# Transformer block with differential attention, short convolution, spatial gating and windowed attention

A Trainium2 kernel in Tile, and a series of changes to it. Each change is traced through the code, then its result is given.

The kernel computes a transformer block for 512 tokens of width 1024: differential attention beside a gated convolution, a per-layer embedding gate, a spatial gating unit, and sliding-window attention with sinks. Weights stream through three "raw" slots; `wsplit` divides each one into a rounded high part (ScalarE) and a remainder (VectorE), and `mm3` adds three products of such parts into a PSUM bank. Generators evacuate the banks, and the `Flow` model decides, by estimated engine times, at which point between matmuls each generator issues its next instructions. Most intermediate tiles share the 81 "r" slots of `ring`, and weights needed over two passes are placed there through `KEPT`. Data dependencies and slot reuse are tracked per tile by the framework, which sets the semaphores.

## The inputs

The reference program's inputs, by name, type and shape:

~~~text
x: float32 [1, 512, 1024]
p: float32 [1, 1, 512, 256]
pre_norm_gain: float32 [1, 1024]
w_in: float32 [1, 1024, 4096]
lambda_q1: float32 [1, 64]
lambda_k1: float32 [1, 64]
lambda_q2: float32 [1, 64]
lambda_k2: float32 [1, 64]
subln_gain: float32 [1, 128]
conv_w: float32 [1, 3, 512]
w_out: float32 [1, 1024, 1024]
post_norm_gain: float32 [1, 1024]
w_ple_proj: float32 [1, 256, 1024]
ple_norm_gain: float32 [1, 1024]
w_ple_gate: float32 [1, 1024, 1024]
a_w_in_2: float32 [1, 1024, 6144]
a_ln_g_2: float32 [1, 2048]
a_ln_b_2: float32 [1, 2048]
a_w_s_2: float32 [1, 8, 128, 128]
a_b_s_2: float32 [1, 8, 128]
a_w_out_2: float32 [1, 2048, 1024]
a_pre_g_2: float32 [1, 1024]
a_post_g_2: float32 [1, 1024]
kv_norm_g_2: float32 [1024]
w_k_2: float32 [1024, 256]
w_v_2: float32 [1024, 256]
b_w_in_2: float32 [1, 1024, 2048]
b_sinks_2: float32 [1, 16]
b_w_out_2: float32 [1, 1024, 1024]
b_pre_g_2: float32 [1, 1024]
b_post_g_2: float32 [1, 1024]
~~~

## The kernel

This version passes the check below.

~~~python
import heapq
import math
from contextlib import ExitStack
import concourse.bass as bass
import concourse.tile as tile
from concourse import mybir
from concourse.masks import make_identity
from concourse._compat import with_exitstack
F32 = mybir.dt.float32
F32R = mybir.dt.float32r
AF = mybir.ActivationFunctionType
ALU = mybir.AluOpType
AX = mybir.AxisListType
PSUM = bass.MemoryType.PSUM
P = 128
T = 512
NT = T // P
KD = 8
EPS = 1e-6
SUBLN_EPS = 1e-5
NEG = -1e30
RING = 81
WRAW = 3
WHL = 3
AHEAD_RAW = 5
AHEAD_HL = 2
LAG_S = 2
F_HALF = 6
POOL_NORM = True
POOL_RES = (2, 3, 4, 5, 6, 7)
HB_WAIT = 1000
POOL_ST6 = True
DENSE_B = (0, 1, 2, 3, 4, 8, 5, 9, 6, 10, 7, 11, 12, 13, 14, 15)
ORDER_B = tuple((pr, b) for pr in range(2) for b in range(4))
WPOOL = (0, 0)
AHEAD_END = 1
H_START = 8000
LAM_AT = 30000
SPLIT = False, False
LAT = 130.0
LAT = 130.0
PACE_A, PACE_B, PACE_LN, PACE_H = 5000, 5000, 8000, 7000
WARM = 10
V_PRE, V_POST, V_PLE, V_APRE, V_APOST, V_KV, V_BPRE = (8 * i for i in range(7))
V_LNG, V_LNB = 56, 72
V_SUB = 88
V_CONV = 89
NVEC = 101
H_NSL, H_ISL, H_QSC = 0, 16, 32
NCST = 40
HALF = (slice(0, 256), slice(256, 512))
SLOPE_A = [2.0 ** (-8 * (h + 1) / 4) for h in range(4)]
SLOPE_B = [2.0 ** (-8.0 * (h + 1) / 16) for h in range(16)]
R_SINK = 0
R_LAM = 16
NROW = 16 + 256
KEPT = [("a_w_out", i) for i in range(8 + 2 * (F_HALF - 4), 16)] + [("w_kv", i) for i in range(4)]
SEQ = (
    [("w_in", i) for i in (0, 1, 2, 3, 4, 5, 8, 9, 10, 11, 6, 7, 12, 13, 14, 15)]
    + [("w_in", 16 + 4 * part + h) for h in range(4) for part in range(4)]
    + [("w_out", i) for i in range(8)]
    + [("w_ple", i) for i in range(2)]
    + [("w_gate", i) for i in range(8)]
    + [("a_w_in", i) for i in range(16)]
    + [("a_w_in", 16 + 16 * z + f) for f in range(16) for z in range(2)]
    + [("a_w_out", i) for i in range(16)]
    + [("w_kv", i) for i in range(4)]
    + [("b_w_in", i) for i in DENSE_B]
    + [("b_w_out", i) for i in (*range(8), *range(8))]
)
KEPT = {i for i, w in enumerate(SEQ) if w in KEPT} | set(range(len(SEQ) - 2, len(SEQ)))
class Flow:
    def __init__(self):
        self.eng = dict(pe=0.0, dve=0.0, act=0.0, pool=0.0, dma=0.0)
        self.ready = {}
        self.heap, self.conds = [], []
        self.seq = 0
    @property
    def t(self):
        return self.eng["pe"]
    def at(self, aps):
        return max((self.ready.get(a.tensor.name, 0.0) + LAT for a in aps), default=0.0)
    def op(self, engine, cost, out, ins, after=0.0):
        end = max(self.eng[engine], self.at(ins), after) + cost
        self.eng[engine] = end
        for o in out:
            self.ready[o.tensor.name] = end
    def spawn(self, gen):
        self.seq += 1
        self._step(gen, self.seq)
    def _step(self, gen, seq):
        try:
            w = next(gen)
        except StopIteration:
            return
        if callable(w):
            self.conds.append((w, seq, gen))
        else:
            at = self.t + w if isinstance(w, (int, float)) else self.at(w)
            heapq.heappush(self.heap, (at, seq, gen))
    def _poll(self):
        again = True
        while again:
            again = False
            for c in list(self.conds):
                if c[0]():
                    self.conds.remove(c)
                    self._step(c[2], c[1])
                    again = True
    def tick(self):
        while self.heap and self.heap[0][0] <= self.t:
            _, seq, gen = heapq.heappop(self.heap)
            self._step(gen, seq)
        self._poll()
    def until(self, cond):
        self._poll()
        while not cond():
            at, seq, gen = heapq.heappop(self.heap)
            self.eng["pe"] = max(self.t, at)
            self._step(gen, seq)
            self._poll()
    def drain(self):
        self.until(lambda: not self.heap and not self.conds)
@with_exitstack
def block(ctx: ExitStack, tc: tile.TileContext, xT, pT, w_in, w_out, w_ple, w_gate, a_w_in, a_w_out,
          w_kv, b_w_in, b_w_out, vecs, rows, bs_rows, gp_rows, csts, w_sT, tri, tabA, tabB, out):
    nc = tc.nc
    drams = dict(w_in=w_in, w_out=w_out, w_ple=w_ple, w_gate=w_gate, a_w_in=a_w_in, a_w_out=a_w_out,
                 w_kv=w_kv, b_w_in=b_w_in, b_w_out=b_w_out)
    const = ctx.enter_context(tc.tile_pool(name="const", bufs=1))
    ring = ctx.enter_context(tc.tile_pool(name="ring", bufs=RING))
    wraw = ctx.enter_context(tc.tile_pool(name="wraw", bufs=WRAW))
    whl = ctx.enter_context(tc.tile_pool(name="whl", bufs=WHL))
    small = ctx.enter_context(tc.tile_pool(name="small", bufs=6))
    psum = ctx.enter_context(tc.tile_pool(name="psum", bufs=8, space=PSUM))
    F = Flow()
    uid = [0]
    def nm(s):
        uid[0] += 1
        return f"{s}_{uid[0]}"
    def rt(name, dt=F32):
        return ring.tile([P, T], dt, tag="r", name=nm(name))
    def rt2(name):
        return rt(name + "h", F32R), rt(name + "l", F32R)
    def pst(name):
        return psum.tile([P, T], F32, tag="ps", name=nm(name))
    def sm(name, n):
        return small.tile([P, n], F32, tag=f"s{n}", name=nm(name))
    def size(a):
        return math.prod(a.shape[1:])
    def is_ap(*args):
        return [a for a in args if not isinstance(a, (int, float, type(None)))]
    def act(o, a, func, bias=0.0, scale=1.0, accum_out=None, after=0.0):
        nc.scalar.activation(o, a, func, bias=bias, scale=scale, accum_out=accum_out)
        ex = is_ap(bias, scale, accum_out)
        F.op("act", 80 + 0.84 * size(o) + 93 * len(ex), [o] + is_ap(accum_out), [a] + is_ap(bias, scale), after)
    def stt(o, a, sc, b, op0, op1):
        nc.vector.scalar_tensor_tensor(o, a, sc, b, op0, op1)
        F.op("dve", 70 + 1.04 * size(o) + 65 * len(is_ap(sc)), [o], [a, b] + is_ap(sc))
    def tt(o, a, b, op, after=0.0):
        nc.vector.tensor_tensor(o, a, b, op)
        F.op("dve", 70 + 1.04 * size(o), [o], [a, b], after)
    def ptt(o, a, b, op):
        nc.gpsimd.tensor_tensor(o, a, b, op)
        F.op("pool", 700 if op == ALU.pow else 100 + 2.4 * size(o), [o], [a, b])
    def ts(o, a, s0, s1, op0, op1=None):
        if op1 is None:
            nc.vector.tensor_scalar(o, a, s0, None, op0)
        else:
            nc.vector.tensor_scalar(o, a, s0, s1, op0, op1)
        F.op("dve", 70 + 0.8 * size(o), [o], [a] + is_ap(s0, s1))
    def addmax(o, a, b, s0, mx):
        nc.vector.tensor_tensor_reduce(o, a, b, 1.0, s0, ALU.add, ALU.max, mx)
        F.op("dve", 90 + 1.04 * size(o), [o, mx], [a, b] + is_ap(s0))
    def recip(o, a):
        nc.vector.reciprocal(o, a)
        F.op("dve", 70 + 8 * size(o), [o], [a])
    def vcopy(o, a):
        nc.vector.tensor_copy(o, a)
        F.op("dve", 70 + 0.8 * size(o), [o], [a])
    def dma(q, o, a, kb=256):
        q.dma_start(o, a)
        F.eng["dma"] = max(F.eng["dma"], F.t) + kb * 2.9
        F.ready[o.tensor.name] = F.eng["dma"] + 2000
    def mm(o, a, b, start, stop, cost=None):
        nc.tensor.matmul(o, a, b, start=start, stop=stop)
        F.op("pe", cost or max(107.0, 2 + b.shape[-1] / 2.4), [o], [a, b])
    def mm3(o, a, b, first, last):
        (ah, al), (bh, bl) = a, b
        mm(o, ah, bh, first, False)
        mm(o, ah, bl, False, False)
        mm(o, al, bh, False, last)
    def transpose(o, a):
        nc.tensor.transpose(o, a, ident)
        F.op("pe", 114, [o], [a])
    raws, hls, wpos = {}, {}, [0, 0, 0, 0]
    def wsplit(n):
        raw = raws.pop(n)
        t0 = F.t
        if n in KEPT:
            his, los = [[rt("wk", F32R) for _ in range(2)] for _ in range(2)]
        else:
            hi = whl.tile([P, 1024], F32R, tag="hi", name=nm("whi"))
            lo = whl.tile([P, 1024], F32R, tag="lo", name=nm("wlo"))
            his, los = [[w[:, :512], w[:, 512:]] for w in (hi, lo)]
        for c in range(2):
            r = raw[:, c * 512:(c + 1) * 512]
            act(his[c], r, AF.Copy, after=t0)
            yield [his[c]]
            if wpos[3] < n:
                yield lambda: wpos[3] >= n
            if c and n >= WPOOL[0] and n % 2 < WPOOL[1]:
                ptt(los[c], r, his[c].bitcast(F32), ALU.subtract)
            else:
                tt(los[c], r, his[c].bitcast(F32), ALU.subtract, after=t0)
        def part(a, n):
            return his[a // 512][:, a % 512:a % 512 + n], los[a // 512][:, a % 512:a % 512 + n]
        hls[n] = part
        wpos[3] = n + 1
    def wload(cur):
        while wpos[0] < min(len(SEQ), cur + AHEAD_RAW + 1):
            name, i = SEQ[wpos[0]]
            raw = wraw.tile([P, 1024], F32, tag="raw", name=nm("raw"))
            raws[wpos[0]] = raw
            if wpos[0] < 3:
                for k in range(2):
                    c = slice(k * 512, k * 512 + 512)
                    dma(nc.sync, raw[:, c], drams[name][i][:, c])
                    dma(nc.sync, x[2 * wpos[0] + k], xT[2 * wpos[0] + k])
                if wpos[0] == 2:
                    for k in (6, 7):
                        dma(nc.sync, x[k], xT[k])
                    for o, a in ((row, rows), (tbA, tabA), (cst, csts), (tbB, tabB)):
                        dma(nc.sync, o, a)
            else:
                dma(nc.sync, raw, drams[name][i], 512)
            wpos[0] += 1
    def wfill(cur):
        wload(cur)
        while wpos[1] < min(len(SEQ), cur + AHEAD_HL + 1 + (AHEAD_END if cur >= len(SEQ) - 6 else 0)):
            wpos[1] += 1
            F.spawn(wsplit(wpos[1] - 1))
    def wget(name, i):
        cur = wpos[2]
        assert SEQ[cur] == (name, i), (SEQ[cur], name, i)
        wfill(cur)
        wpos[2] += 1
        need(hls, cur)
        return hls.pop(cur)
    def need(d, *keys):
        F.until(lambda: all(k in d for k in keys))
        return d[keys[0]]
    def hneed(d, k, half):
        if half is None:
            return need(d, k)
        a = need(d, (k, half))
        return [t[:, HALF[half]] for t in a]
    def fm(name, c0, acts, n=KD, half=None, ws=None):
        o = pst(name)
        if half is not None:
            o = o[:, HALF[half]]
        for k in range(n):
            if k % 8 == 0:
                w = ws[k // 8] if ws else wget(name, c0 + k // 8)
            a = hneed(acts, k, half)
            mm3(o, w(k % 8 * P, P), a, k == 0, k == n - 1)
            F.tick()
        return o
    def ko(name, c0, acts, n=KD, half=None):
        os = [pst(name) for _ in range(4)]
        if half is not None:
            os = [o[:, HALF[half]] for o in os]
        for k in range(n):
            if k % 2 == 0:
                w = wget(name, c0 + k // 2)
            a = hneed(acts, k, half)
            for i, (p, q) in enumerate(((0, 0), (0, 1), (1, 0)) if k == 0 else ()):
                for f in range(4):
                    mm(os[f], w(f * P, P)[p], a[q], i == 0, False)
            for f in range(4):
                if k:
                    mm3(os[f], w(k % 2 * 512 + f * P, P), a, False, k == n - 1)
                F.tick()
        return os
    def tm(name, c0, acts):
        os = [pst(name) for _ in range(NT)]
        for k in range(KD):
            if k % 2 == 0:
                w = wget(name, c0 + k // 2)
            a = need(acts, k)
            for t in range(NT):
                q = slice(t * P, (t + 1) * P)
                mm3(os[t], (a[0][:, q], a[1][:, q]), w(k % 2 * 512, 512), k == 0, k == KD - 1)
                F.tick()
        return os
    def gsplit(src, d, key, name, gain=None, dst=None):
        hi, lo = dst or rt2(name)
        if gain is None:
            act(hi, src, AF.Copy)
        else:
            act(hi, src, AF.Copy, scale=gain)
        yield [hi]
        if gain is None:
            tt(lo, src, hi.bitcast(F32), ALU.subtract)
        else:
            stt(lo, src, gain, hi.bitcast(F32), ALU.mult, ALU.subtract)
        if d is not None:
            d[key] = (hi, lo)
    class Stat:
        def __init__(self, n=KD, split=False, add2=None):
            self.total, self.split = n, split
            self.add2 = add2 or tt
            self.acc, self.n, self.last = [None] * 2, [0] * 2, [None] * 2
        def add(self, src, half=None):
            c, hs = (slice(0, T), (0, 1)) if half is None else (HALF[half], (half,))
            sq = rt("sq")
            act(sq[:, c], src if src.shape[-1] == c.stop - c.start else src[:, c], AF.Square)
            yield [sq]
            n = self.n[hs[0]]
            for h in hs:
                self.n[h] += 1
            if n == 0:
                for h in hs:
                    self.acc[h] = sq
            elif self.split and n == self.total - 1:
                for h in hs:
                    self.last[h] = sq
            else:
                a = self.acc[hs[0]]
                self.add2(a[:, c], a[:, c], sq[:, c], ALU.add)
        def parts(self):
            return [[a for a in (self.acc[h], self.last[h]) if a is not None] for h in range(2)]
    def cols(parts, name, n, eps, half=None):
        ts_ = range(NT) if half is None else (2 * half, 2 * half + 1)
        o = pst("st")
        for t in ts_:
            for i, a in enumerate(parts[t // 2]):
                mm(o[:, t:t + 1], a[:, t * P:(t + 1) * P], ones, i == 0, i == len(parts[t // 2]) - 1, 214)
        var = sm("var", NT)
        c = slice(ts_[0], ts_[-1] + 1)
        ts(var[:, c], o[:, c], 1.0 / n, eps, ALU.mult, ALU.add)
        r = small.tile([P, NT], F32, tag="rstd", name=nm("rstd"), bufs=4)
        ptt(r[:, c], var[:, c], mhalf[:, c], ALU.pow)
        return r
    def bcast(r, half=None):
        o = pst("bc")
        for t in range(NT) if half is None else (2 * half, 2 * half + 1):
            mm(o[:, t * P:(t + 1) * P], r[:, t:t + 1].to_broadcast([P, P]), ident, True, True, 224)
        return o
    def norm(stat, d, name, n=1024, eps=EPS, copy=True, half=None):
        key = name if half is None else (name, half)
        yield lambda: all(stat.n[h] == stat.total for h in ((0, 1) if half is None else (half,)))
        p = stat.parts()
        yield p[0] + p[1] if half is None else p[half]
        r = cols(p, name, n, eps, half)
        d[name + "c" if half is None else (name + "c", half)] = r
        yield [r]
        o = bcast(r, half)
        if copy:
            rb = rt(name + "rb")
            act(rb, o, AF.Copy)
            d[key] = rb
        else:
            d[key] = o
    D = {}
    x = [rt("x") for _ in range(KD)]
    vec = const.tile([P, NVEC], F32, name="vec")
    nc.sync.dma_start(vec, vecs)
    row = const.tile([P, NROW], F32, name="row")
    cst = const.tile([P, NCST], F32, name="cst")
    tbA = const.tile([P, T], F32, name="tbA")
    tbB = const.tile([P, 256], F32, name="tbB")
    ident = const.tile([P, P], F32, name="ident")
    make_identity(nc, ident)
    ones = const.tile([P, 1], F32, name="ones")
    nc.vector.memset(ones, 1.0)
    onesq = const.tile([P, P], F32, name="onesq")
    nc.vector.memset(onesq, 1.0)
    mhalf = const.tile([P, 16], F32, name="mhalf")
    nc.vector.memset(mhalf, -0.5)
    def v1(base, j):
        return vec[:, base + j:base + j + 1]
    def half_silu2(ps, rb, name, d, key):
        z = rt(name)
        tt(z, ps, rb, ALU.mult)
        th = rt(name + "t")
        act(th, z, AF.Tanh, scale=0.5)
        yield [th]
        o = rt(name + "s")
        stt(o, th, 1.0, z, ALU.add, ALU.mult)
        d[key] = o
    h1 = {}
    wload(0)
    warm = pst("warm")
    for _ in range(WARM):
        nc.tensor.matmul(warm[:, :P], onesq, onesq, start=True, stop=True)
    st = Stat()
    def first_stat(k):
        yield 1500 * k
        yield from st.add(x[k])
    w = None
    for k in range(KD):
        if k < 2 * WHL:
            if k % 2 == 0:
                w = wsplit(k // 2)
                next(w)
                wpos[1] += 1
        hi, lo = rt2("h1")
        act(hi, x[k], AF.Copy, scale=v1(V_PRE, k))
        if k < 2 * WHL:
            next(w, None)
        stt(lo, x[k], v1(V_PRE, k), hi.bitcast(F32), ALU.mult, ALU.subtract)
        h1[k] = hi, lo
    for k in range(KD):
        F.spawn(first_stat(k))
    F.spawn(norm(st, D, "n1"))
    lambda_init = 0.8 - 0.6 * math.exp(-0.3 * 0)
    nlam = const.tile([P, 1], F32, name="nlam")
    gsub = const.tile([P, 1], F32, name="gsub")
    hg = const.tile([P, KD], F32, name="hg")
    def lam():
        yield LAM_AT
        pr = small.tile([P, 64], F32, tag="lampr", name="lampr", bufs=1)
        ls = sm("ls", 2)
        for i in range(2):
            c = R_LAM + 128 * i
            tt(pr, row[:, c:c + 64], row[:, c + 64:c + 128], ALU.mult)
            nc.vector.tensor_reduce(ls[:, i:i + 1], pr, AX.X, ALU.add)
        le = sm("le", 2)
        act(le, ls, AF.Exp)
        yield [le]
        tt(nlam, le[:, 1:2], le[:, 0:1], ALU.subtract)
        ts(nlam, nlam, lambda_init, None, ALU.subtract)
        ts(gsub, vec[:, V_SUB:V_SUB + 1], 0.5 * (1.0 - lambda_init), None, ALU.mult)
        ts(hg, vec[:, V_PLE:V_PLE + KD], 0.5, None, ALU.mult)
        D["lam"] = True
    F.spawn(lam())
    Q, K, V = {}, {}, {}
    LO, HI = slice(0, 64), slice(64, 128)
    def ev_q(o, scale, rb, d, key):
        yield lambda: rb in D
        f = rt("ev")
        stt(f, o, scale, D[rb], ALU.mult, ALU.mult)
        st = [rt("qs", F32R) for _ in range(2)]
        act(st[0][LO], f[LO], AF.Copy)
        act(st[1][HI], f[HI], AF.Copy)
        yield st
        tt(st[0][HI], f[LO], st[0][LO].bitcast(F32), ALU.subtract)
        tt(st[1][LO], f[HI], st[1][HI].bitcast(F32), ALU.subtract)
        d[key] = st
    def ev_k(o, rb, d, key):
        yield lambda: rb in D
        f = rt("ev")
        tt(f, o, D[rb], ALU.mult)
        got = []
        for a, b in ((LO, HI), (HI, LO)):
            kh = rt("kh", F32R)
            act(kh[a], f[a], AF.Copy)
            vcopy(kh[b], f[a])
            got.append([kh])
        yield [got[0][0], got[1][0]]
        for i, (a, b) in enumerate(((LO, HI), (HI, LO))):
            kl = rt("kl", F32R)
            for c in (a, b):
                tt(kl[c], f[a], got[i][0][a].bitcast(F32), ALU.subtract)
            got[i].append(kl)
        d[key] = got
    def scores(o, q, k):
        mm(o, q, k[0], True, False)
        mm(o, q, k[1], False, True)
    def ev_rows(o, t, d, key):
        f = rt("ev")
        ts(f, o, D["n1c"][:, t:t + 1], None, ALU.mult)
        yield from gsplit(f, d, key, "v")
    A, MIX, SZA, done = {}, {}, {}, [0] * 4
    def attn_unit(h, b):
        kk = (b + 1) * P
        qs = slice(b * P, (b + 1) * P)
        nmx = sm("nmx", 2)
        ssum = sm("ssum", 2)
        es = []
        for m in range(2):
            o = pst("sc")
            scores(o[:, :kk], Q[h][m][:, qs], [a[:, :kk] for a in K[h][m]])
            es.append(o)
        yield es
        for m in range(2):
            o = es[m]
            es[m] = rt("s")
            addmax(es[m][:, :kk], o[:, :kk], tbA[:, T - kk:], -3e38, nmx[:, m:m + 1])
        neg = sm("neg", 2)
        ts(neg, nmx, -SLOPE_A[h], None, ALU.mult)
        for m in range(2):
            act(es[m][:, :kk], es[m][:, :kk], AF.Exp, bias=neg[:, m:m + 1], scale=SLOPE_A[h],
                accum_out=ssum[:, m:m + 1])
        yield es
        yield lambda: "lam" in D
        rs = sm("rs", 2)
        recip(rs, ssum)
        tt(rs[:, 1:2], rs[:, 1:2], nlam, ALU.mult)
        ts(es[0][:, :kk], es[0][:, :kk], rs[:, 0:1], None, ALU.mult)
        stt(es[0][:, :kk], es[1][:, :kk], rs[:, 1:2], es[0][:, :kk], ALU.mult, ALU.add)
        yield [es[0]]
        if (h, 0) not in A:
            for j in range(NT):
                A[h, j] = rt2("pt")
        o = pst("tr")
        for j in range(b + 1):
            js = slice(j * P, (j + 1) * P)
            transpose(o[:, js], es[0][:, js])
        for j in range(b + 1):
            act(A[h, j][0][:, qs], o[:, j * P:(j + 1) * P], AF.Copy)
        yield [A[h, b][0]]
        for j in range(b + 1):
            tt(A[h, j][1][:, qs], o[:, j * P:(j + 1) * P], A[h, j][0][:, qs].bitcast(F32), ALU.subtract)
        done[h] += 1
        if done[h] == NT:
            yield [A[h, NT - 1][1]]
            yield from attn_pv(h)
    def attn_pv(h):
        yield lambda: all(j in V for j in range(NT))
        yield [a for j in range(NT) for a in V[j]]
        o = pst("pv")
        d = slice(h * P, (h + 1) * P)
        for j in range(NT):
            c = slice(j * P, T)
            ph, pl = A.pop((h, j))
            mm3(o[:, c], [a[:, d] for a in V[j]], (ph[:, c], pl[:, c]), j == 0, j == NT - 1)
        yield [o]
        sq = rt("asq")
        act(sq, o, AF.Square)
        yield [sq]
        r = cols([[sq], [sq]], "an", P, SUBLN_EPS)
        yield [r]
        bc = bcast(r)
        rb = rt("anrb")
        act(rb, bc, AF.Copy)
        yield [rb]
        at = rt("at")
        stt(at, o, gsub, rb, ALU.mult, ALU.mult)
        yield lambda: h in SZA
        tt(at, at, SZA[h], ALU.mult)
        yield [at]
        yield from gsplit(at, MIX, 3 + h, "ya")
    def attn_master():
        for h in range(4):
            yield lambda: h in Q and h in K
            yield [K[h][1][1], Q[h][1]]
            for b in range(NT):
                F.spawn(attn_unit(h, b))
                yield PACE_A
    C = {}
    def ev_mul(o, rb, key):
        f = rt(key[0])
        tt(f, o, rb, ALU.mult)
        C[key] = f
        return
        yield
    def conv(h, o, rb):
        uf = rt("uf")
        tt(uf, o, rb, ALU.mult)
        g = rt("g")
        ptt(g, C.pop(("c", h)), uf, ALU.mult)
        yield [g]
        cv = rt("cv")
        act(cv, g, AF.Copy, scale=v1(V_CONV, 8 + h))
        yield [cv]
        for i in (1, 2):
            stt(cv[:, i:], g[:, :T - i], v1(V_CONV, 8 - 4 * i + h), cv[:, i:], ALU.mult, ALU.add)
        yield lambda: ("b", h) in C
        b = C.pop(("b", h))
        tt(cv, cv, b, ALU.mult)
        yield lambda: ("z", h) in C
        tt(cv, cv, C.pop(("z", h)), ALU.mult)
        yield [cv]
        yield from gsplit(cv, MIX, h if h < 3 else 7, "yc")
    def ev_b(o, rb, key):
        f = rt("b")
        stt(f, o, 0.5, rb, ALU.mult, ALU.mult)
        C[key] = f
        return
        yield
    os = ko("w_in", 0, h1)
    for h in range(4):
        F.spawn(ev_q(os[h], 64 ** -0.5 / SLOPE_A[h], "n1", Q, h))
    F.spawn(attn_master())
    for h in range(2):
        F.spawn(ev_k(fm("w_in", 4 + h, h1), "n1", K, h))
    for t, o in enumerate(tm("w_in", 8, h1)):
        F.spawn(ev_rows(o, t, V, t))
    for h in range(2, 4):
        F.spawn(ev_k(fm("w_in", 4 + h, h1), "n1", K, h))
    rb1 = need(D, "n1")
    for h in range(4):
        F.spawn(half_silu2(fm("w_in", 12 + h, h1), rb1, "za", SZA, h))
    for h in range(4):
        F.spawn(half_silu2(fm("w_in", 16 + h, h1), rb1, "zc", C, ("z", h)))
        F.spawn(ev_b(fm("w_in", 20 + h, h1), rb1, ("b", h)))
        F.spawn(ev_mul(fm("w_in", 24 + h, h1), rb1, ("c", h)))
        F.spawn(conv(h, fm("w_in", 28 + h, h1), rb1))
    def ev_out(o, ys, st, base, f, half=None):
        c = slice(0, T) if half is None else HALF[half]
        if f not in ys:
            ys[f] = rt("y")
        sq = st.add(o, half)
        w = next(sq)
        act(ys[f][:, c], o, AF.Copy, scale=v1(base, f))
        yield w
        yield from sq
    def residual(res, ys, key, xs, sp, gain, half=None):
        dk = key if half is None else (key, half)
        c = slice(0, T) if half is None else HALF[half]
        yield lambda: dk in D
        yield [D[dk]]
        rb = D[dk][:, c]
        prev = None
        for f in range(KD):
            y = ys[f]
            tt(y[:, c], y[:, c], rb, ALU.mult)
            if f not in xs:
                xs[f] = y
                sp["t", f] = rt2("res")
            o = y
            (ptt if f in POOL_RES else tt)(o[:, c], y[:, c], res[f][:, c], ALU.add)
            hi, lo = sp["t", f]
            act(hi[:, c], o[:, c], AF.Copy, scale=1.0 if gain is None else v1(gain, f))
            if prev is not None:
                res_lo(*prev)
            prev = (o[:, c], hi[:, c], lo[:, c], gain, f, sp, half)
            yield [y]
        yield [prev[1]]
        res_lo(*prev)
    def res_lo(o, hi, lo, gain, f, sp, half):
        if gain is None:
            tt(lo, o, hi.bitcast(F32), ALU.subtract)
        else:
            stt(lo, o, v1(gain, f), hi.bitcast(F32), ALU.mult, ALU.subtract)
        sp[f if half is None else (f, half)] = sp["t", f]
    xr = [rt("xr") for _ in range(KD)]
    for k in range(KD):
        dma(nc.sync, xr[k], xT[k])
    PP = {}
    for k in range(2):
        t = rt("p")
        dma(nc.sync, t, pT[k])
        F.spawn(gsplit(t, PP, k, "p"))
    st, ys = Stat(split=SPLIT[0]), {}
    for f, o in enumerate(ko("w_out", 0, MIX)):
        F.spawn(ev_out(o, ys, st, V_POST, f))
    for f in range(4, 8):
        F.spawn(ev_out(fm("w_out", f, MIX), ys, st, V_POST, f))
    F.spawn(norm(st, D, "n2", copy=False))
    X2, G2, E = {}, {}, {}
    F.spawn(residual(xr, ys, "n2", X2, G2, None))
    st_e = Stat()
    def ev_e(o, f):
        e = rt("e")
        act(e, o, AF.Copy)
        E["raw", f] = e
        yield lambda: all(k in G2 for k in range(KD))
        yield 700 * f
        yield from st_e.add(e)
    def e_norm():
        yield from norm(st_e, D, "n3")
        for f in range(KD):
            e = E.pop(("raw", f))
            stt(e, e, hg[:, f:f + 1], D["n3"], ALU.mult, ALU.mult)
            E[f] = e
            yield [e]
    for c in range(2):
        w = wget("w_ple", c)
        for i in range(4):
            o = pst("e")
            for k in range(2):
                mm3(o, w((i * 2 + k) * P, P), need(PP, k), k == 0, k == 1)
                F.tick()
            F.spawn(ev_e(o, c * 4 + i))
    F.spawn(e_norm())
    X3, H2 = {}, {}
    st4 = Stat()
    def ev_gate(o, f):
        th = rt("th")
        act(th, o, AF.Tanh, scale=0.5)
        yield [th]
        yield lambda: f in E
        stt(th, th, 1.0, E.pop(f), ALU.add, ALU.mult)
        y = rt("x3")
        tt(y, th, X2.pop(f), ALU.add)
        X3[f] = y
        yield [y]
        yield from gsplit(y, H2, f, "h2", v1(V_APRE, f))
        yield from st4.add(y)
    for f, o in enumerate(ko("w_gate", 0, G2)):
        F.spawn(ev_gate(o, f))
    for f in range(4, 8):
        F.spawn(ev_gate(fm("w_gate", f, G2), f))
    F.spawn(norm(st4, D, "n4"))
    VR, VN, BN, S = {}, {}, {}, {}
    def ev_gv(o, t, c):
        yield lambda: "n4c" in D
        f = rt("gv")
        act(f, o, AF.Gelu_apprx_tanh, scale=D["n4c"][:, t:t + 1])
        VR[t, c] = f
        yield [f]
        if c == 0:
            BN[t] = small.tile([P, 4, 6], F32, tag="bns", name=nm("bns"), bufs=4)
        nc.vector.bn_stats(BN[t][:, c], f)
        F.op("dve", 600, [BN[t]], [f])
        if c == 3:
            mv = small.tile([P, 2], F32, tag="mv", name=nm("mv"), bufs=4)
            nc.vector.bn_aggr(mv, BN[t])
            F.op("dve", 100, [mv], [BN[t]])
            var = sm("lnv", 1)
            ts(var, mv[:, 1:2], EPS, None, ALU.add)
            r = small.tile([P, 1], F32, tag="lnr", name=nm("lnr"), bufs=4)
            ptt(r, var, mhalf[:, :1], ALU.pow)
            BN["mv", t] = (mv, r)
    def ln(c):
        for t in range(NT):
            yield lambda: ("mv", t) in BN
            mv, r = BN["mv", t]
            f = VR.pop((t, c))
            ts(f, f, mv[:, 0:1], r, ALU.subtract, ALU.mult)
            F.spawn(gsplit(f, VN, (t, c), "vn"))
            yield [f]
    def ln_all():
        for c in range(4):
            yield from ln(c)
            yield PACE_LN
    def spatial_weights():
        wst = [rt("wst"), rt("wst")]
        trit = const.tile([P, P], F32, name="trit")
        dma(nc.sync, trit, tri, 64)
        for i in range(2):
            dma(nc.sync, wst[i], w_sT[i])
        yield wst
        for i in range(2):
            v = wst[i].rearrange("p (g t) -> p g t", t=P)
            tt(v, v, trit.unsqueeze(1).to_broadcast([P, 4, P]), ALU.mult)
        for i in range(4):
            w = rt("ws", F32R)
            v = w.rearrange("p (g s t) -> p g s t", s=2, t=P)
            src = wst[i // 2][:, i % 2 * 256:i % 2 * 256 + 256].rearrange("p (g t) -> p g t", t=P)
            yield [wst[i // 2]]
            yield from gsplit(src, None, None, "ws", None, (v[:, :, 0], v[:, :, 1]))
            S["w", i] = w
        for i in range(2):
            o = pst("rs")
            mm(o, onesq, wst[i], True, True, 865)
            b = rt("bs")
            dma(nc.sync, b, bs_rows[i])
            rs = rt("rs")
            yield [o]
            act(rs, o, AF.Copy)
            S["rs", i], S["bs", i] = rs, b
    F.spawn(spatial_weights())
    for c in range(4):
        for t, o in enumerate(tm("a_w_in", 4 * c, H2)):
            F.spawn(ev_gv(o, t, c))
    F.spawn(ln_all())
    rb4 = need(D, "n4")
    Y2, UZ = {}, {}
    def ev_u(o, f):
        u = rt("gu")
        tt(u, o, rb4, ALU.mult)
        act(u, u, AF.Gelu_apprx_tanh)
        UZ["u", f] = u
        return
        yield
    def ev_z(o, f):
        yield from half_silu2(o, rb4, "gz", UZ, ("z", f))
        u = UZ.pop(("u", f))
        stt(u, u, 0.5, UZ.pop(("z", f)), ALU.mult, ALU.mult)
        UZ[f] = u
    def spatial(f):
        g, c = f // 2, f // 4
        cs = slice((f % 4) * P, (f % 4 + 1) * P)
        gs = slice((g % 4) * P, (g % 4 + 1) * P)
        for t in range(NT):
            need(VN, (t, c))
        need(S, ("w", g // 2), ("rs", g // 4))
        w = S["w", g // 2][:, g % 2 * 256:g % 2 * 256 + 256]
        os = [pst("sp") for _ in range(2)]
        for t in range(NT):
            o = os[t // 2][:, HALF[t % 2]]
            mm(o, VN[t, c][0][:, cs], w, True, False)
            mm(o, VN[t, c][1][:, cs], w, False, True)
            F.tick()
        F.spawn(ev_sp(os, f, g, gs))
    def ev_sp(os, f, g, gs):
        b2 = small.tile([P, P], F32, tag="b2", name=nm("b2"), bufs=2)
        stt(b2, S["rs", g // 4][:, gs], v1(V_LNB, f), S["bs", g // 4][:, gs], ALU.mult, ALU.add)
        s = rt("sp")
        yield [os[0]]
        for i in range(2):
            sv = s[:, HALF[i]].rearrange("p (n t) -> p n t", t=P)
            ov = os[i].rearrange("p (n s t) -> p n s t", s=2, t=P)
            stt(sv, ov[:, :, 1], v1(V_LNG, f), b2.unsqueeze(1).to_broadcast([P, 2, P]), ALU.mult, ALU.add)
            stt(sv, ov[:, :, 0], v1(V_LNG, f), sv, ALU.mult, ALU.add)
        yield lambda: f in UZ
        tt(s, s, UZ.pop(f), ALU.mult)
        yield [s]
        yield from gsplit(s, Y2, f, "y2")
    for f in range(16):
        F.spawn(ev_u(fm("a_w_in", 16 + f, H2), f))
        F.spawn(ev_z(fm("a_w_in", 32 + f, H2), f))
        if f >= LAG_S:
            spatial(f - LAG_S)
    for f in range(16 - LAG_S, 16):
        spatial(f)
    st, ys = Stat(split=SPLIT[1]), {}
    for f, o in enumerate(ko("a_w_out", 0, Y2, 16)):
        F.spawn(ev_out(o, ys, st, V_APOST, f))
    HH, HK, HB = {}, {}, {}
    YH = {}
    for k in range(16):
        need(Y2, k)
        YH[k, 0] = YH[k, 1] = Y2[k]
    for f in range(4, F_HALF):
        F.spawn(ev_out(fm("a_w_out", 8 + 2 * (f - 4), Y2, 16), ys, st, V_APOST, f))
    ws = {}
    for half in range(2):
        for f in range(F_HALF, 8):
            for i in range(2):
                if half == 0:
                    ws[f, i] = wget("a_w_out", 8 + 2 * (f - 4) + i)
            F.spawn(ev_out(fm("a_w_out", 0, YH, 16, half, [ws[f, 0], ws[f, 1]]), ys, st, V_APOST, f, half))
        F.spawn(norm(st, D, "n5", copy=False, half=half))
        F.spawn(residual(X3, ys, "n5", HH, HK, V_KV, half))
    st6 = Stat(add2=ptt if POOL_ST6 else None)
    def h_stat(half):
        for f in range(KD):
            yield lambda: (f, half) in HK
            F.spawn(st6.add(HH[f], half))
    def h_b():
        for f in range(KD):
            yield lambda: (f, 1) in HK
            yield HB_WAIT
            F.spawn(gsplit(HH[f], HB, f, "hb", v1(V_BPRE, f)))
    F.spawn(h_b())
    F.spawn(h_stat(0))
    F.spawn(h_stat(1))
    ok = [pst("kv") for _ in range(4)]
    for half in range(2):
        hs = HALF[half]
        for k in range(KD):
            if k % 2 == 0 and half == 0:
                ws[k // 2] = wget("w_kv", k // 2)
            w = ws[k // 2]
            a = hneed(HK, k, half)
            c = k % 2 * 512
            for i in range(2):
                mm3(ok[i][:, hs], w(c + i * P, P), a, k == 0, k == KD - 1)
                F.tick()
            for t in range(2):
                q = slice(t * P, (t + 1) * P)
                mm3(ok[2 + t][:, hs], (a[0][:, q], a[1][:, q]), w(c + 256, 256), k == 0, k == KD - 1)
                F.tick()
    F.spawn(norm(st6, D, "n6"))
    KS, VZ, QB, SZB, YB, TB = {}, {}, {}, {}, {}, {}
    def ev_v(o, t):
        yield lambda: "n6" in D
        f = rt("vf")
        ts(f[:, :256], o, D["n6c"][:, t:t + 1], None, ALU.mult)
        hi, lo = rt2("vz")
        hv = hi.rearrange("p (h c) -> p h c", c=P)
        lv = lo.rearrange("p (h c) -> p h c", c=P)
        fv = f[:, :256].rearrange("p (h d) -> p h d", d=64)
        for s in range(2):
            nz = slice(64 * s, 64 * s + 64)
            zz = slice(64 - 64 * s, 128 - 64 * s)
            act(hv[:, s::2, nz], fv[:, s::2], AF.Copy)
            nc.gpsimd.memset(hv[:, s::2, zz].bitcast(F32), 0.0)
            nc.gpsimd.memset(lv[:, s::2, zz].bitcast(F32), 0.0)
        yield [hv]
        for s in range(2):
            nz = slice(64 * s, 64 * s + 64)
            tt(lv[:, s::2, nz], fv[:, s::2], hv[:, s::2, nz].bitcast(F32), ALU.subtract)
        VZ[t] = (hv, lv)
    for i in range(2):
        F.spawn(ev_k(ok[i], "n6", KS, i))
    for t in range(NT):
        F.spawn(ev_v(ok[2 + t % 2][:, HALF[t // 2]], t))
    sinkp = const.tile([P, 16], F32, name="sinkp")
    tt(sinkp, row[:, R_SINK:R_SINK + 16], cst[:, H_ISL:H_ISL + 16], ALU.mult)
    PO = {}
    def swa_unit(pr, b, s):
        nb = 1 if b == 0 else 2
        kw = nb * P
        ksl = slice((b + 1) * P - kw, (b + 1) * P)
        bq = slice(b * P, (b + 1) * P)
        h0 = 8 * pr + 4 * s
        mx = sm("bmx", 4)
        sums = sm("bsum", 4)
        os = [pst("bsc"), pst("bsc")]
        oo = [os[i // 2][:, (i % 2) * 256:(i % 2) * 256 + kw] for i in range(4)]
        for i in range(4):
            scores(oo[i], QB[4 * pr + i][s][:, bq], [a[:, ksl] for a in KS[pr][s]])
        yield os
        es = [rt("be"), rt("be")]
        ev = [es[i // 2][:, (i % 2) * 256:(i % 2) * 256 + kw] for i in range(4)]
        for i in range(4):
            addmax(ev[i], oo[i], tbB[:, 256 - kw:], sinkp[:, h0 + i:h0 + i + 1], mx[:, i:i + 1])
        neg = sm("bneg", 4)
        tt(neg, mx, cst[:, H_NSL + h0:H_NSL + h0 + 4], ALU.mult)
        for i in range(4):
            act(ev[i], ev[i], AF.Exp, bias=neg[:, i:i + 1], scale=SLOPE_B[h0 + i], accum_out=sums[:, i:i + 1])
        dn = sm("bdn", 4)
        tt(dn, neg, row[:, R_SINK + h0:R_SINK + h0 + 4], ALU.add)
        act(dn, dn, AF.Exp)
        yield [dn]
        tt(dn, dn, sums, ALU.add)
        rd = sm("brd", 4)
        recip(rd, dn)
        for j in range(2):
            e = es[j].rearrange("p (i k) -> p i k", k=256)[:, :, :kw]
            r = rd[:, 2 * j:2 * j + 2].unsqueeze(2).to_broadcast([P, 2, kw])
            (ptt if POOL_NORM else tt)(e, e, r, ALU.mult)
        yield es
        hd = 2 * pr + s
        if (pr, b) not in PO:
            PO[pr, b] = [pst("bpv"), 0]
        po = PO[pr, b]
        pts = []
        for kb in range(nb):
            o = pst("btr")
            for i in range(4):
                transpose(o[:, i * P:(i + 1) * P], ev[i][:, kb * P:(kb + 1) * P])
            pts.append({})
            yield from gsplit(o, pts[-1], 0, "bp")
        yield [a for p in pts for a in p[0]]
        for kb in range(nb):
            t = b - nb + 1 + kb
            yield lambda: t in VZ
            mm3(po[0], [a[:, hd] for a in VZ[t]], pts[kb][0], po[1] == 0, po[1] == 2 * nb - 1)
            po[1] += 1
        if po[1] == 2 * nb:
            yield lambda: all(4 * pr + i in SZB for i in range(4))
            yield [po[0]]
            if (pr, "y") not in PO:
                PO[pr, "y"] = [rt2("yb") for _ in range(4)]
            yb = PO[pr, "y"]
            y = rt("y4")
            for i in range(4):
                stt(y[:, i * P:(i + 1) * P], po[0][:, i * P:(i + 1) * P], 0.5, SZB[4 * pr + i][:, bq],
                    ALU.mult, ALU.mult)
            for i in range(4):
                act(yb[i][0][:, bq], y[:, i * P:(i + 1) * P], AF.Copy)
            yield [yb[3][0]]
            for i in range(4):
                tt(yb[i][1][:, bq], y[:, i * P:(i + 1) * P], yb[i][0][:, bq].bitcast(F32), ALU.subtract)
            half = b // 2
            PO[pr, "n", half] = PO.get((pr, "n", half), 0) + 1
            if PO[pr, "n", half] == 2:
                for i in range(4):
                    YB[4 * pr + i, half] = yb[i]
    def swa_master():
        for pr, b in ORDER_B:
            yield lambda: pr in KS and all(4 * pr + i in QB for i in range(4))
            yield [QB[4 * pr + 3][1], KS[pr][1][1]]
            for s in range(2):
                F.spawn(swa_unit(pr, b, s))
                yield PACE_B
    gpost = [rt("gp") for _ in range(2)]
    for j in range(2):
        dma(nc.sync, gpost[j], gp_rows[j])
    HT = {}
    def h_tokens():
        yield H_START
        for t in range(NT):
            for j in range(2):
                yield PACE_H
                o = pst("ht")
                for f in range(4):
                    transpose(o[:, f * P:(f + 1) * P], HH[4 * j + f][:, t * P:(t + 1) * P])
                HT[t, j] = rt("ht")
                yield [o]
                act(HT[t, j], o, AF.Copy)
    F.spawn(swa_master())
    for n, i in enumerate(DENSE_B):
        if n == 8:
            F.spawn(h_tokens())
        o = fm("b_w_in", i, HB)
        if i < 8:
            F.spawn(ev_q(o, cst[:, H_QSC + i:H_QSC + i + 1], "n6", QB, i))
        else:
            F.spawn(half_silu2(o, need(D, "n6"), "bz", SZB, i - 8))
    Y, SS = {}, {}
    def ev_last(o, t, j):
        if t not in SS:
            SS[t] = sm("ss", 2)
        sq, y = rt("sq"), rt("y")
        act(sq, o, AF.Square, accum_out=SS[t][:, j:j + 1])
        Y[t, j] = y
        if j == 0:
            tt(y, o, gpost[j], ALU.mult)
            yield [SS[t]]
            ts(SS[t][:, :1], SS[t][:, :1], 1.0 / 1024, EPS, ALU.mult, ALU.add)
            return
        var = sm("var1", 1)
        stt(var, SS[t][:, 1:], 1.0 / 1024, SS[t][:, :1], ALU.mult, ALU.add)
        r = small.tile([P, 1], F32, tag="rstd1", name=nm("rstd"), bufs=4)
        ptt(r, var, mhalf[:, :1], ALU.pow)
        tt(y, o, gpost[j], ALU.mult)
        yield [r]
        for j in (1, 0):
            for c in HALF:
                y = Y[t, j]
                stt(y[:, c], y[:, c], r, HT[t, j][:, c], ALU.mult, ALU.add)
                (nc.scalar if t == 3 and not c.start else nc.sync).dma_start(out[t][:, j * 512 + c.start:j * 512 + c.stop], y[:, c])
    def last(o, t, k, w):
        q = slice(t * P, (t + 1) * P)
        a = need(YB, (k, t // 2))
        mm3(o, (a[0][:, q], a[1][:, q]), w(k % 2 * 512, 512), k == 0, k == KD - 1)
        F.tick()
    for half in range(2):
        for j in range(2):
            os = [pst("b_w_out") for _ in range(2)]
            ws = []
            for k in range(KD):
                if k % 2 == 0:
                    ws.append(wget("b_w_out", 4 * j + k // 2))
                for t in range(2 if not half or not j or k < 4 else 1):
                    last(os[t], 2 * half + t, k, ws[k // 2])
            F.spawn(ev_last(os[0], 2 * half, j))
            if half and j:
                for k in range(4, KD):
                    last(os[1], 3, k, ws[k // 2])
            F.spawn(ev_last(os[1], 2 * half + 1, j))
    F.drain()
_ORDER = ["xT", "pT", "w_in", "w_out", "w_ple", "w_gate", "a_w_in", "a_w_out", "w_kv", "b_w_in", "b_w_out",
          "vecs", "rows", "bs_rows", "gp_rows", "csts", "w_sT", "tri", "tabA", "tabB"]
def _layout(i):
    import numpy as np
    def fm(w):
        k, f = w.shape
        return w.reshape(k // 1024, 8, P, f // P, P).transpose(3, 0, 2, 1, 4).reshape(-1, P, 1024)
    def tm(w):
        k, f = w.shape
        return w.reshape(k // 256, 2, P, f // 512, 512).transpose(3, 0, 2, 1, 4).reshape(-1, P, 1024)
    def half(w):
        return np.concatenate([tm(w[:, :512]), fm(w[:, 512:])])
    a = {}
    a["xT"] = i["x"][0].T.reshape(8, P, T)
    a["pT"] = i["p"][0, 0].T.reshape(2, P, T)
    w = i["w_in"][0]
    q, k, v, za, b, c, u, zc = (w[:, 512 * j:512 * j + 512] for j in range(8))
    a["w_in"] = np.concatenate([tm(q), fm(k), tm(v), fm(za), fm(zc), fm(b), fm(c), fm(u)])
    a["w_out"] = half(i["w_out"][0].reshape(8, P, 1024)[[4, 5, 6, 0, 1, 2, 3, 7]].reshape(1024, 1024))
    w = i["w_ple_proj"][0]
    a["w_ple"] = w.reshape(2, P, 2, 4, P).transpose(2, 1, 3, 0, 4).reshape(2, P, 1024)
    a["w_gate"] = half(i["w_ple_gate"][0])
    w = i["a_w_in_2"][0]
    a["a_w_in"] = np.concatenate([tm(w[:, 2048:4096]), fm(w[:, :2048]), fm(w[:, 4096:])])
    a["a_w_out"] = half(i["a_w_out_2"][0])
    a["w_kv"] = tm(np.concatenate([i["w_k_2"], i["w_v_2"]], axis=1))
    heads = [8 * p + 4 * s + j for p in range(2) for j in range(4) for s in range(2)]
    cols = np.concatenate([np.arange(64 * h, 64 * h + 64) for h in heads])
    w = i["b_w_in_2"][0]
    a["b_w_in"] = np.concatenate([fm(w[:, :1024][:, cols]), fm(w[:, 1024:][:, cols])])
    w = i["b_w_out_2"][0][cols]
    a["b_w_out"] = tm(w)
    feat = [i[n].reshape(-1, P).T for n in ("pre_norm_gain", "post_norm_gain", "ple_norm_gain", "a_pre_g_2",
                                            "a_post_g_2", "kv_norm_g_2", "b_pre_g_2",
                                            "a_ln_g_2", "a_ln_b_2", "subln_gain", "conv_w")]
    a["vecs"] = np.concatenate(feat, axis=1)
    lam = [i[n].reshape(-1) for n in ("lambda_q1", "lambda_k1", "lambda_q2", "lambda_k2")]
    r = np.concatenate([i["b_sinks_2"].reshape(-1)] + lam)
    a["rows"] = np.broadcast_to(r, (P, NROW))
    a["bs_rows"] = np.broadcast_to(i["a_b_s_2"].reshape(2, 1, 512), (2, P, 512))
    a["gp_rows"] = np.broadcast_to(i["b_post_g_2"].reshape(2, 1, 512), (2, P, 512))
    a["w_sT"] = i["a_w_s_2"][0].transpose(2, 0, 1).reshape(P, 2, 512).transpose(1, 0, 2)
    f32 = np.float32
    s, t = np.arange(P)[:, None], np.arange(P)[None]
    a["tri"] = (t >= s).astype(f32)
    r, c = np.arange(P)[:, None], np.arange(T)[None]
    d = np.abs(r - (c - 384)).astype(f32)
    ok = (c - 384) // 64 <= r // 64
    a["tabA"] = np.where(ok, -d, f32(NEG)).astype(f32)
    c = np.arange(256)[None]
    d = (128 + r - c).astype(f32)
    a["tabB"] = np.where((d >= 0) & (d < 128), -d, f32(NEG)).astype(f32)
    sl = np.array(SLOPE_B, f32)
    qsc = np.array([[64 ** -0.5 / SLOPE_B[8 * (t // 4) + 4 * (p // 64) + t % 4] for t in range(8)] for p in range(P)])
    a["csts"] = np.concatenate([np.tile(-sl, (P, 1)), np.tile((1 / sl.astype(np.float64)), (P, 1)), qsc], axis=1).astype(f32)
    return {n: np.ascontiguousarray(a[n]) for n in _ORDER}
def build(shapes):
    import concourse.bacc as bacc
    nc = bacc.Bacc("TRN2", target_bir_lowering=False, num_devices=1)
    args = [nc.dram_tensor(f"in_{n}", shapes[n], F32, kind="ExternalInput").ap() for n in _ORDER]
    o = nc.dram_tensor("out_0", (NT, P, 1024), F32, kind="ExternalOutput").ap()
    with tile.TileContext(nc) as tc, tc.manual_schedule():
        block(tc, *args, o)
    return nc
def kernel(**inputs):
    import numpy as np
    from concourse.bass_utils import run_bass_kernel_spmd
    a = _layout({n: np.asarray(v) for n, v in inputs.items()})
    nc = build({n: v.shape for n, v in a.items()})
    r = run_bass_kernel_spmd(nc, [{f"in_{n}": v for n, v in a.items()}], core_ids=[0])
    got = np.asarray(r.results[0]["out_0"])
    return got.reshape(1, T, 1024)
~~~

## The check

Each version is built for the chip and then run in the instruction-level simulator with its race detector on. The run must end, and the outputs must be finite and agree with the reference within bounds. A version can fail by a data race (a PSUM bank conflict among them), a semaphore race, a deadlock, NaN or inf, wrong values, a read of memory that it has not written, or a refusal by the build. The simulator fills memory that was never written with NaN and refuses most reads of bytes that still belong to an earlier tile. Tile gives a tile its slot at its first write; tiles of one tag take their slots in the order in which the code first writes them, while other ready work may be reordered; a deadlock over slots is found when the kernel is built.

## Change 1, to the kernel above

This one passes the check and is taken as given; some later changes start from it.

~~~diff
--- before.py
+++ after.py
@@ -25,9 +25,9 @@
 AHEAD_RAW = 5
 AHEAD_HL = 2
 LAG_S = 2
-F_HALF = 6
+F_HALF = 7
 POOL_NORM = True
-POOL_RES = (2, 3, 4, 5, 6, 7)
+POOL_RES = (1, 2, 3, 4, 5, 6, 7)
 HB_WAIT = 1000
 POOL_ST6 = True
 DENSE_B = (0, 1, 2, 3, 4, 8, 5, 9, 6, 10, 7, 11, 12, 13, 14, 15)
@@ -35,12 +35,11 @@
 WPOOL = (0, 0)
 AHEAD_END = 1
 H_START = 8000
-LAM_AT = 30000
-SPLIT = False, False
+SPLIT = True, True
 LAT = 130.0
 LAT = 130.0
-PACE_A, PACE_B, PACE_LN, PACE_H = 5000, 5000, 8000, 7000
-WARM = 10
+PACE_A, PACE_B, PACE_LN, PACE_H = 5000, 5750, 8000, 7000
+WARM = 8
 V_PRE, V_POST, V_PLE, V_APRE, V_APOST, V_KV, V_BPRE = (8 * i for i in range(7))
 V_LNG, V_LNB = 56, 72
 V_SUB = 88
@@ -193,7 +192,7 @@
     def transpose(o, a):
         nc.tensor.transpose(o, a, ident)
         F.op("pe", 114, [o], [a])
-    raws, hls, wpos = {}, {}, [0, 0, 0, 0]
+    raws, hls, wpos = {}, {}, [0, 0, 0]
     def wsplit(n):
         raw = raws.pop(n)
         t0 = F.t
@@ -207,8 +206,6 @@
             r = raw[:, c * 512:(c + 1) * 512]
             act(his[c], r, AF.Copy, after=t0)
             yield [his[c]]
-            if wpos[3] < n:
-                yield lambda: wpos[3] >= n
             if c and n >= WPOOL[0] and n % 2 < WPOOL[1]:
                 ptt(los[c], r, his[c].bitcast(F32), ALU.subtract)
             else:
@@ -216,7 +213,6 @@
         def part(a, n):
             return his[a // 512][:, a % 512:a % 512 + n], los[a // 512][:, a % 512:a % 512 + n]
         hls[n] = part
-        wpos[3] = n + 1
     def wload(cur):
         while wpos[0] < min(len(SEQ), cur + AHEAD_RAW + 1):
             name, i = SEQ[wpos[0]]
@@ -419,7 +415,7 @@
     gsub = const.tile([P, 1], F32, name="gsub")
     hg = const.tile([P, KD], F32, name="hg")
     def lam():
-        yield LAM_AT
+        yield 20000
         pr = small.tile([P, 64], F32, tag="lampr", name="lampr", bufs=1)
         ls = sm("ls", 2)
         for i in range(2):
~~~

## Change 2, on top of change 1

~~~diff
--- before.py
+++ after.py
@@ -270,12 +270,8 @@
             if k % 2 == 0:
                 w = wget(name, c0 + k // 2)
             a = hneed(acts, k, half)
-            for i, (p, q) in enumerate(((0, 0), (0, 1), (1, 0)) if k == 0 else ()):
-                for f in range(4):
-                    mm(os[f], w(f * P, P)[p], a[q], i == 0, False)
             for f in range(4):
-                if k:
-                    mm3(os[f], w(k % 2 * 512 + f * P, P), a, False, k == n - 1)
+                mm3(os[f], w(k % 2 * 512 + f * P, P), a, k == 0, k == n - 1)
                 F.tick()
         return os
     def tm(name, c0, acts):
@@ -363,9 +359,13 @@
     vec = const.tile([P, NVEC], F32, name="vec")
     nc.sync.dma_start(vec, vecs)
     row = const.tile([P, NROW], F32, name="row")
+    nc.gpsimd.dma_start(row, rows)
     cst = const.tile([P, NCST], F32, name="cst")
+    nc.gpsimd.dma_start(cst, csts)
     tbA = const.tile([P, T], F32, name="tbA")
+    nc.gpsimd.dma_start(tbA, tabA)
     tbB = const.tile([P, 256], F32, name="tbB")
+    nc.gpsimd.dma_start(tbB, tabB)
     ident = const.tile([P, P], F32, name="ident")
     make_identity(nc, ident)
     ones = const.tile([P, 1], F32, name="ones")
~~~

The change folds ko's separate k == 0 matmul order into the common mm3 loop, and adds gpsimd DMAs that load row, cst, tbA and tbB besides the sync DMAs in wload. Two things are to be checked: whether each bank in os opens with its only start=True matmul, and whether the two DMA writes to each constant tile are ordered with each other and its readers.

`pst` makes each of the four tiles in `os` [128, 512] F32, 2048 bytes per partition, one PSUM bank. `mm3` hands `first` only to its `ah`, `bh` matmul and passes False to the other two. The loop now passes `k == 0`, so of the 24 matmuls into a bank (48 for n = 16) exactly one starts, and it is the first issued there. The TensorE page of the Trainium skill states that MATMULs start and complete in program order, so no partial sum precedes the clearing. `f = 0` now reads a low part before `f = 3` reads a high one, but `wget` returns only once `hls` holds the weight, after both `los` writes were issued.

The gpsimd DMAs stand directly after the `const.tile` lines. `wload(0)` follows and issues the sync DMAs when `wpos[0] == 2`. The two queues alone do not order these loads, but write-after-write on a tile is tracked, so the second load waits for the first. `lam`, `attn_unit`, `ev_q` and `swa_unit` are issued after `wload(0)` and wait for that second write. Both loads carry the same bytes.

Verdict: it passes the check.

Result: the version passed the check.

## Change 3, on top of change 2

~~~diff
--- before.py
+++ after.py
@@ -30,15 +30,14 @@
 POOL_RES = (1, 2, 3, 4, 5, 6, 7)
 HB_WAIT = 1000
 POOL_ST6 = True
-DENSE_B = (0, 1, 2, 3, 4, 8, 5, 9, 6, 10, 7, 11, 12, 13, 14, 15)
-ORDER_B = tuple((pr, b) for pr in range(2) for b in range(4))
+DENSE_B = (0, 1, 2, 3, 4, 5, 6, 7, 8, 9, 10, 11, 12, 13, 14, 15)
+ORDER_B = ((0, 0), (0, 1), (1, 0), (1, 1), (0, 2), (1, 2), (0, 3), (1, 3))
 WPOOL = (0, 0)
 AHEAD_END = 1
-H_START = 8000
-SPLIT = True, True
+H_START = 0
 LAT = 130.0
 LAT = 130.0
-PACE_A, PACE_B, PACE_LN, PACE_H = 5000, 5750, 8000, 7000
+PACE_A, PACE_B, PACE_LN, PACE_H = 5000, 5500, 8000, 4000
 WARM = 8
 V_PRE, V_POST, V_PLE, V_APRE, V_APOST, V_KV, V_BPRE = (8 * i for i in range(7))
 V_LNG, V_LNB = 56, 72
@@ -196,7 +195,7 @@
     def wsplit(n):
         raw = raws.pop(n)
         t0 = F.t
-        if n in KEPT:
+        if SEQ[n] in KEPT:
             his, los = [[rt("wk", F32R) for _ in range(2)] for _ in range(2)]
         else:
             hi = whl.tile([P, 1024], F32R, tag="hi", name=nm("whi"))
@@ -226,8 +225,6 @@
                 if wpos[0] == 2:
                     for k in (6, 7):
                         dma(nc.sync, x[k], xT[k])
-                    for o, a in ((row, rows), (tbA, tabA), (cst, csts), (tbB, tabB)):
-                        dma(nc.sync, o, a)
             else:
                 dma(nc.sync, raw, drams[name][i], 512)
             wpos[0] += 1
@@ -640,7 +637,7 @@
         t = rt("p")
         dma(nc.sync, t, pT[k])
         F.spawn(gsplit(t, PP, k, "p"))
-    st, ys = Stat(split=SPLIT[0]), {}
+    st, ys = Stat(split=True), {}
     for f, o in enumerate(ko("w_out", 0, MIX)):
         F.spawn(ev_out(o, ys, st, V_POST, f))
     for f in range(4, 8):
@@ -804,7 +801,7 @@
             spatial(f - LAG_S)
     for f in range(16 - LAG_S, 16):
         spatial(f)
-    st, ys = Stat(split=SPLIT[1]), {}
+    st, ys = Stat(split=True), {}
     for f, o in enumerate(ko("a_w_out", 0, Y2, 16)):
         F.spawn(ev_out(o, ys, st, V_APOST, f))
     HH, HK, HB = {}, {}, {}
@@ -1003,7 +1000,7 @@
             for c in HALF:
                 y = Y[t, j]
                 stt(y[:, c], y[:, c], r, HT[t, j][:, c], ALU.mult, ALU.add)
-                (nc.scalar if t == 3 and not c.start else nc.sync).dma_start(out[t][:, j * 512 + c.start:j * 512 + c.stop], y[:, c])
+                (nc.sync if c.start else nc.scalar).dma_start(out[t][:, j * 512 + c.start:j * 512 + c.stop], y[:, c])
     def last(o, t, k, w):
         q = slice(t * P, (t + 1) * P)
         a = need(YB, (k, t // 2))
~~~

The change tests SEQ[n] against KEPT, reorders DENSE_B and ORDER_B, starts h_tokens earlier, drops wload's four constant loads, fixes split=True and moves more output DMAs to nc.scalar. Two things are to be checked: whether every weight held in ws across both halves has a slot until its last matmul, and whether PO tiles waiting for SZB leave fm a "ps" slot.

`KEPT` is rebound to `{i for i, w in enumerate(SEQ) if w in KEPT} | ...`, a set of integers, while `SEQ[n]` is a tuple. The test is never true, so every weight takes "hi" and "lo" from `whl`, three slots each. With `F_HALF` 7, `a_w_out` 14 and 15 stay in `ws` until half 1. Fetching them issues the splits of `w_kv` 0 and 1: 14, 15 and `w_kv` 0 fill the "hi" slots, and the first Copy of `w_kv` 1 waits.

`tc.manual_schedule()` makes ScalarE issue its instructions in the order written, so half 0's Square in `ev_out` stands behind that Copy. `cols` of "n5" reads the Square. `Flow` issues it about 1 µs into half 1, ahead of the end of the 24 matmuls (2.6 µs) on weight 14. PE therefore stops there, 14 keeps its slot, and the Copy never runs. The second Copy of `w_kv` 0 is behind it too, so `w_kv` 0, 1 and 2 keep the "raw" slots and the load of `w_kv` 3 waits.

Four held `w_kv` weights would also exceed three slots, but later. `PO` tiles come later still.

Verdict: it deadlocks.

Result: the version deadlocked.

~~~text
DeadlockException: Deadlock detected!
Tile raw_1175_5854 (needed by I-5855, InstDMACopy from kernel.py::180) is waiting for a slot of tag 'raw' of pool 'wraw' (bufs=3); all of that tag's slots are held by raw_1161_5748, raw_1167_5785, raw_1170_5818.
Tile whi_1179_5861 (needed by I-5863, InstActivation from kernel.py::152) is waiting for a slot of tag 'hi' of pool 'whl' (bufs=3); all of that tag's slots are held by whi_1168_5787, whi_1171_5820, whi_1176_5856.
If the tiles on a line above must be live at the same time, raise bufs= for their tag or give some of them another tag.
  line 1092, in kernel: nc = build({n: v.shape for n, v in a.items()})
  line 1085, in build: with tile.TileContext(nc) as tc, tc.manual_schedule():
~~~

## Change 4, on top of change 1

~~~diff
--- before.py
+++ after.py
@@ -196,7 +196,7 @@
     def wsplit(n):
         raw = raws.pop(n)
         t0 = F.t
-        if n in KEPT:
+        if SEQ[n] in KEPT:
             his, los = [[rt("wk", F32R) for _ in range(2)] for _ in range(2)]
         else:
             hi = whl.tile([P, 1024], F32R, tag="hi", name=nm("whi"))
@@ -206,10 +206,7 @@
             r = raw[:, c * 512:(c + 1) * 512]
             act(his[c], r, AF.Copy, after=t0)
             yield [his[c]]
-            if c and n >= WPOOL[0] and n % 2 < WPOOL[1]:
-                ptt(los[c], r, his[c].bitcast(F32), ALU.subtract)
-            else:
-                tt(los[c], r, his[c].bitcast(F32), ALU.subtract, after=t0)
+            tt(los[c], r, his[c].bitcast(F32), ALU.subtract, after=t0)
         def part(a, n):
             return his[a // 512][:, a % 512:a % 512 + n], los[a // 512][:, a % 512:a % 512 + n]
         hls[n] = part
~~~

The change makes wsplit test SEQ[n] instead of n against KEPT, and removes the branch that could compute the second los on gpsimd. Two things are to be checked: whether the a_w_out and w_kv weights held in ws over both halves keep their slots until their last matmul, and whether tt writes every los[c] before a matmul reads it.

Three "hi" slots exist in `whl`, and the held weights avoid them only through the `KEPT` branch. `KEPT` holds indices from `enumerate(SEQ)`, whereas `SEQ[n]` is a pair such as ("w_kv", 1), so the branch is now dead. At the two `wget` calls for `ws[7, 0]` and `ws[7, 1]`, "hi" tiles exist for `a_w_out` 14, 15 and `w_kv` 0, and ScalarE is handed the first Copy of `w_kv` 1, a fourth.

That Copy needs weight 14 released, after `k` = 7 of half 1. Before that point PE meets the `cols` matmuls of half 0, which `F.tick` issues once the 295 ns Square and its latencies have passed; 24 matmuls of half 1 take 2.6 µs. `cols` reads the Square, and the Square is queued on ScalarE behind the waiting Copy. The circle is closed. "raw" is full as well: `w_kv` 0 lacks its second Copy, 1 and 2 are unsplit, and the load of 3 waits.

`WPOOL` is (0, 0), so the removed gpsimd branch never ran, and `hls[n]` is set after both `tt` writes. The later four `w_kv` weights would overfill "hi" too.

Verdict: it deadlocks.

Result: the version deadlocked.

~~~text
DeadlockException: Deadlock detected!
Tile raw_1175_5854 (needed by I-5855, InstDMACopy from kernel.py::181) is waiting for a slot of tag 'raw' of pool 'wraw' (bufs=3); all of that tag's slots are held by raw_1161_5748, raw_1167_5785, raw_1170_5818.
Tile whi_1179_5861 (needed by I-5863, InstActivation from kernel.py::153) is waiting for a slot of tag 'hi' of pool 'whl' (bufs=3); all of that tag's slots are held by whi_1168_5787, whi_1171_5820, whi_1176_5856.
If the tiles on a line above must be live at the same time, raise bufs= for their tag or give some of them another tag.
  line 1092, in kernel: nc = build({n: v.shape for n, v in a.items()})
  line 1085, in build: with tile.TileContext(nc) as tc, tc.manual_schedule():
~~~

## Change 5, to the kernel above

~~~diff
--- before.py
+++ after.py
@@ -367,9 +367,13 @@
     vec = const.tile([P, NVEC], F32, name="vec")
     nc.sync.dma_start(vec, vecs)
     row = const.tile([P, NROW], F32, name="row")
+    nc.gpsimd.dma_start(row, rows)
     cst = const.tile([P, NCST], F32, name="cst")
+    nc.gpsimd.dma_start(cst, csts)
     tbA = const.tile([P, T], F32, name="tbA")
+    nc.gpsimd.dma_start(tbA, tabA)
     tbB = const.tile([P, 256], F32, name="tbB")
+    nc.gpsimd.dma_start(tbB, tabB)
     ident = const.tile([P, P], F32, name="ident")
     make_identity(nc, ident)
     ones = const.tile([P, 1], F32, name="ones")
@@ -419,7 +423,7 @@
     gsub = const.tile([P, 1], F32, name="gsub")
     hg = const.tile([P, KD], F32, name="hg")
     def lam():
-        yield LAM_AT
+        yield 20000
         pr = small.tile([P, 64], F32, tag="lampr", name="lampr", bufs=1)
         ls = sm("ls", 2)
         for i in range(2):
@@ -644,7 +648,7 @@
         t = rt("p")
         dma(nc.sync, t, pT[k])
         F.spawn(gsplit(t, PP, k, "p"))
-    st, ys = Stat(split=SPLIT[0]), {}
+    st, ys = Stat(split=True), {}
     for f, o in enumerate(ko("w_out", 0, MIX)):
         F.spawn(ev_out(o, ys, st, V_POST, f))
     for f in range(4, 8):
~~~

The change adds gpsimd DMAs for row, cst, tbA and tbB beside the loads in wload, starts lam at 20000, and sets split=True for the first residual's Stat. Two things are to be checked: whether both writes of each constant tile are ordered with each other and its reads, and whether cols for "n2" sums acc and last while both tiles still hold their slots.

The four gpsimd DMAs are issued beside the `const.tile` lines, and `wload(0)` issues the sync DMAs of the same tiles afterwards. The DMA page of the Trainium skill says that queues do not order two transfers and that the completion semaphore does. Write-after-write is tracked per tile, so the second load waits for the first. `lam` is spawned after `wload(0)`. With 20000 it is issued earlier in `Flow` time, but its reads of `row` still follow both writes, which carry equal bytes.

In `Stat`, count 0 sets `acc`, counts 1 to 6 are added into it, and count 7 becomes `last` for both halves: 1 + 6 + 1 = 8 squares. `norm` waits for both counts to reach 8. For each `t`, `cols` starts on `acc` and stops on `last`, so the next column's start clears bits in a bank with no open group.

A slot is held until the last access, so `last` survives until these matmuls. Live "r" tiles then are at most `xr` 8, `ys` 8, `MIX` 16, `PP` 4, raw `E` 8 and the two sums: 46, plus at most a few squares in flight, against 81.

Verdict: it passes the check.

Result: the version passed the check.
